# A change to a kernel

A Trainium2 kernel in raw Bass. Each change is traced through the code before it is run; then its result is given, and at the end why.

## The inputs

From the reference program:

~~~python
D_MODEL = 2048
BATCH = 1
SEQ = 256
DEPTH = 1
MIX_WIDTH = D_MODEL
DIFF_WIDTH = MIX_WIDTH // 2
MLA_WIDTH = MIX_WIDTH - DIFF_WIDTH
DIFF_HEAD_DIM = 64
DIFF_V_DIM = 2 * DIFF_HEAD_DIM
DIFF_HEADS = DIFF_WIDTH // DIFF_V_DIM
DIFF_ROT_DIM = DIFF_HEAD_DIM // 4
ROPE_THETA = 500000.0
LAMBDA_INIT_STD = 0.1
MLA_V_DIM = 128
MLA_HEADS = MLA_WIDTH // MLA_V_DIM
MLA_NOPE_DIM = 128
MLA_ROPE_DIM = 64
MLA_ROPE_THETA = 10000.0
Q_LORA_RANK = D_MODEL // 4
KV_LORA_RANK = D_MODEL // 8
D_FF = 4 * D_MODEL
Q_BLOCK = 128
NORM_EPS = 1e-6
N_MOD = 6
DIFF_Q_COLS = DIFF_HEADS * 2 * DIFF_HEAD_DIM
DIFF_K_COLS = DIFF_HEADS * 2 * DIFF_HEAD_DIM
DIFF_V_COLS = DIFF_HEADS * DIFF_V_DIM
IN_COLS = DIFF_Q_COLS + DIFF_K_COLS + DIFF_V_COLS + Q_LORA_RANK + KV_LORA_RANK + MLA_ROPE_DIM
HEAD_DIM = 128
MOBA_HEADS = 8
MOBA_BLOCK = 256
MOBA_TOPK = 3
DSA_HEADS = 8
IDX_HEADS = 16
IDX_DIM = 64
DSA_TOPK_MAX = 256
D_FF_2 = 4 * D_MODEL
ROPE_THETA_2 = 10000.0
Q_CHUNK = 32
RMS_EPS = 1e-6
def setup_inputs(seed=0):
    out = dict(first_inputs(seed))
    for name, value in second_inputs(seed + 1).items():
        if name != "x":
            out[name + "_2"] = value
    return out
def setup_inputs(seed=0):
    import zlib
    import numpy as np
    out = dict(_drawn_inputs(seed))
    spreads = {}
    factors = {'g_norm_mix': 5.476,
     'lambda_q1': 3.966,
     'lambda_k1': 5.527,
     'lambda_q2': 8.0,
     'lambda_k2': 8.0,
     'g_diff_sub': 4.765,
     'g_q_a': 8.0,
     'g_kv_a': 6.742,
     'g_norm_ffn': 2.827,
     'g_pre_mix_2': 2.905,
     'g_post_mix_2': 16.339,
     'g_pre_ffn_2': 49.662,
     'g_post_ffn_2': 89.151}
    for name, (base, spread) in spreads.items():
        noise = np.random.default_rng([zlib.crc32(name.encode()), seed]).standard_normal(out[name].shape)
        drawn = base * np.exp(spread * noise) if base else spread * noise
        out[name] = __import__('jax').numpy.asarray(drawn.astype(out[name].dtype))
    for name, factor in factors.items():
        out[name] = (out[name] * factor).astype(out[name].dtype)
    return out
~~~

## The kernel

This version passes the check below. Parts that the changes do not touch are left out, as marked.

~~~python
from contextlib import ExitStack
import numpy as np
import concourse.bass as bass
from concourse import mybir
ALU = mybir.AluOpType
ACT = mybir.ActivationFunctionType
AX = mybir.AxisListType
F32 = mybir.dt.float32
F32R = mybir.dt.float32r
I32 = mybir.dt.int32
P = 128
D = 2048
S = 256
QT = S // P
KT = D // P
EPS = 1e-6
HEADS = 8
# ... lines 18 to 22 left out
LAMBDA_INIT = 0.2
# ... lines 24 to 30 left out
CK = 2
NC = 512
CHUNK = CK * NC
FULL, HALF = KT // CK, KT // CK // 2
RAW, SPLIT = 4, 4
MIDDLE = 4
START = 4
ADA = 2
# ... lines 39 to 45 left out
    first, chunk, group = {}, 0, 0
    for name, groups, chunks in phases:
        first[name] = (chunk, group)
        chunk, group = chunk + chunks, group + groups
    first["end"] = (chunk, group)
    return first
def constants():
    def turn(dim, half, width=P):
# ... lines 54 to 79 left out
    at, n = {}, 0
    for name, m in parts:
        at[name] = (n, n + m.shape[1])
# ... lines 83 to 97 left out
def build(nc, A, out, at):
# ... lines 99 to 108 left out
    with ctx:
        def sb(name, shape, dt=F32):
            return ctx.enter_context(nc.sbuf_tensor(name, shape, dt))
        def sem(name):
            return ctx.enter_context(nc.semaphore(name))
        xT = sb("xT", [P, KT, S])
        acts = sb("acts", [P, KT, 2 * S], F32R)
# ... lines 116 to 120 left out
        consts = sb("consts_sb", [P, at["inv_d"][1]])
        vecs = sb("vecs", [P, VECS])
        mods = sb("mods", [P, 2 * N_MOD * KT])
        silu = sb("silu", [P, 3 * KT])
# ... lines 125 to 130 stand in the diff
        work = sb("work", [P, 7, 4 * S])
        with nc.sbuf_tensor("proj", [P, 56, S], F32) as proj:
            pass
        y = sb("y", [P, KT, S])
        f_acts = sb("f_acts", [P, KT, 2 * S], F32R)
        ps = ctx.enter_context(nc.psum_tensor("ps", [P, 8, 512], F32))
# ... lines 137 to 139 left out
        ident, ones = const("ident"), const("ones")
# ... lines 141 to 143 left out
        v_st = work[:, 2, :].rearrange("p (t n) -> p t n", n=NC)
        scores = [work[:, 3 + t, :].rearrange("p (j n) -> p j n", n=S) for t in range(QT)]
        pT = work[:, 5:7, :].rearrange("p t (j n) -> p t j n", n=S)
        ada_acc = lambda a: work[:, 2 * a:2 * a + 2, :].rearrange("p a n -> p (a n)")
# ... lines 148 to 153 stand in the diff
        pos_i = cross[0:1, 0, :].bitcast(I32)
        pos_f = cross[0:1, 1, :]
        pos = work[:, 4, 0:S]
        ang = [work[:, 4, (1 + k) * S:(2 + k) * S] for k in range(3)]
        norm_tmp = proj[:, 32:48, :]
        sq_sum, sq_piece = proj[:, 48:52, :], [proj[:, 52:56, :], cross]
        start_ring = [proj[:, 16 + 8 * k:24 + 8 * k, :].rearrange("p t n -> p (t n)") for k in range(START)]
        DQ, DK, DV, QL, KL, KPE, VM, QN, QR, KN = 0, 8, 16, 24, 28, 52, 24, 32, 40, 44
        MQ, MK, MV, SQ, SK, SV, QI = 0, 8, 16, 24, 32, 40, 48
        GA, GB = 8, 32
        vtok = lambda tile: proj[:, tile:tile + 8, :].rearrange("p (t a) n -> p t (a n)", t=QT)
        xtok = lambda: proj[:, 0:16, :].rearrange("p (t a) n -> p t (a n)", t=QT)
        consts_landed, x_landed, out_stored = sem("consts_landed"), sem("x_landed"), sem("out_stored")
        raw_landed = [sem(f"raw_landed{i}") for i in range(RAW)]
        start_landed = [sem(f"start_landed{i}") for i in range(START)]
        ada_landed = [sem(f"ada_landed{i}") for i in range(ADA)]
        hi_ready, lo_ready, weights_used = sem("hi_ready"), sem("lo_ready"), sem("weights_used")
        group_out = sem("group_out")
        squared, ff_hi, gate_exp, gate_plus, gated = (sem(n) for n in ("squared", "ff_hi", "gate_exp", "gate_plus", "gated"))
        relued = sem("relued")
        y_summed = sem("y_summed")
        ada_used, acc_cleared, seg_reduced, mod_ready = (sem(n) for n in ("ada_used", "acc_cleared", "seg_reduced", "mod_ready"))
        vecs_turned, vecs_ready, silu_exp, silu_ready = (sem(n) for n in ("vecs_turned", "vecs_ready", "silu_exp", "silu_ready"))
        lam_exp_in, lam_exp, lam_row, lam_spread, lam_ready = (sem(n) for n in ("lam_exp_in", "lam_exp", "lam_row", "lam_spread", "lam_ready"))
        pos_ready, pos_spread, pos_copied, pool_step, angle_ready, sin_ready = (
            sem(n) for n in ("pos_ready", "pos_spread", "pos_copied", "pool_step", "angle_ready", "sin_ready"))
        x_turned, x_ready = sem("x_turned"), sem("x_ready")
        dve_link = sem("dve_link")
        sq_ready, sq_added, sum_ready, sum_spread, normed, n_hi, acts_ready, cols_ready = (
            sem(n) for n in ("sq_ready", "sq_added", "sum_ready", "sum_spread", "normed", "n_hi", "acts_ready", "cols_ready"))
        mean_ready, root_taken = sem("mean_ready"), sem("root_taken")
        x_updated = sem("x_updated")
        turned, rope_step, roped, staged, q_staged, scored, masked, row_max, neg_max, exp_done, inv_sum, second_scaled, probs_ready = (
# ... lines 187 to 193 stand in the diff
        y_turned, y_copied = sem("y_turned"), sem("y_copied")
        PARTS = {first[p][0] + c: k for p, k in (("kvlat", 2), ("qb", 4), ("ki2", 2)) for c in range(FULL)}
        def landed(n):
# ... lines 197 to 210 left out
        split0, count = {}, 0
# ... lines 212 to 219 left out
        def _(sp):
            n_consts = 0
            def load(dst, src):
                sp.dma_start(dst, src).then_inc(consts_landed, 16)
# ... lines 224 to 258 left out
            def loop(phase, w, col, pairs, per=FULL):
                n0 = first[phase][0]
                with sp.Fori(0, pairs) as i:
                    groups(n0, i * (2 * per), w, i * (2 * NC) + col, per)
# ... lines 263 to 281 left out
            loop("out1", tiled["w_out"], 0, 2)
# ... lines 283 to 292 left out
            groups(first["v2a"][0], 0, w, 4 * NC, FULL)
# ... lines 294 to 296 left out
            for c in range(FULL):
                n = first["ki2"][0] + c
                rows = w[:, CK * c:CK * c + CK, 14 * NC:14 * NC + 80]
                chunk(n, 0, (slot(n, 144)[:, :, IDX_DIM:144], rows), (slot(n, 144)[:, :, 0:IDX_DIM], rows[:, :, 0:IDX_DIM]))
            loop("gates", w, 14 * NC + 80, 4)
            loop("moba", tiled["w_moba_out_2"], 0, 2, HALF)
# ... lines 303 to 312 stand in the diff
            step = [0]
            def segment(n0, w, seg):
                half = D // ADA
# ... lines 316 to 324 left out
            def link(ins):
                step[0] += 1
                ins.then_inc(pool_step, 1)
                pool.wait_ge(pool_step, step[0])
# ... lines 329 to 336 left out
            for k, inv in enumerate(("inv_m", "inv_d")):
                link(nc.gpsimd.tensor_scalar(ang[0], pos, const(inv), None, ALU.mult))
                for s, lead in enumerate((0.25, 0.0)):
# ... lines 340 to 343 left out
                    src = ang[0]
                    for c in (c1, c2, c3):
                        link(nc.gpsimd.tensor_scalar(ang[2], ang[1], -c, None, ALU.mult))
                        link(nc.gpsimd.tensor_tensor(a, src, ang[2], ALU.add))
                        src = a
# ... lines 349 to 356 left out
        def _(act):
            def split_chunk(n, d=0):
                if n >= END:
                    return
                act.wait_ge(raw_landed[n % RAW], landed(n) + d * (16 // RAW))
                if n >= SPLIT:
                    act.wait_ge(weights_used, n - SPLIT + 1 + d)
                nc.scalar.activation(hi[n % SPLIT][:, :], raw[n % RAW][:, :], ACT.Copy).then_inc(hi_ready, 1)
            def group(n, g, per=FULL, d=0, dg=0, kind="plain", up=0, dup=0, tile=None):
                for c in range(per):
                    split_chunk(n + c + SPLIT, d)
                if kind == "up":
                    act.wait_ge(acts_ready, split0["ffn" if up < 4 * QUARTERS else "preffn"] + 4)
                    act.wait_ge(squared, up + 1 + dup)
                    nc.scalar.activation(f_acts[:, tile, 0:S], cross[:, :, :], ACT.Copy).then_inc(ff_hi, 1)
                if kind == "gate":
                    act.wait_ge(weights_used, n + per + d)
                    act.wait_ge(group_out, g + dg)
                    nc.scalar.activation(cross[:, :, :], out_banks(g), ACT.Exp, scale=-1.0).then_inc(gate_exp, 1)
# ... lines 376 to 381 left out
            def loop(phase, pairs, per=FULL, kind="plain"):
                n0, g0 = first[phase]
                with act.Fori(0, pairs) as i:
                    for u in range(2):
                        group(n0 + u * per, g0 + u, per, i * (2 * per), i * 2, kind=kind)
            def squared_groups(phase, name, src, g1=0):
                n0, g0 = first[phase]
                for q in range(4):
                    group(n0 + FULL * (g1 + q), g0 + g1 + q)
                    act.wait_ge(group_out, g0 + g1 + q + 1)
                    square(name, q, src)
            roots = [0]
            def root(dst, mean):
                roots[0] += 1
                act.wait_ge(mean_ready, roots[0])
                nc.scalar.activation(dst, mean, ACT.Sqrt).then_inc(root_taken, 1)
# ... lines 398 to 439 left out
            act.wait_ge(acts_ready, split0["qlat"] + 1)
            act.wait_ge(group_out, first["qb"][1])
# ... lines 442 to 450 left out
            act.wait_ge(group_out, first["out1"][1])
            def attention(kind, q0, v0):
                it0, its = KINDS[kind]
                per = 2 if kind == "diff" else 4
                with act.Fori(it0 + 1, it0 + 1 + its) as step:
                    i = step - (it0 + 1)
                    act.wait_ge(group_out, first["out1" if kind in ("diff", "mla") else "gates"][1])
# ... lines 458 to 468 left out
                    for t in range(QT):
                        act.wait_ge(p_turned, i * 2 + (2 * it0 + t + 1))
                        nc.scalar.activation(pT[:, :, 0:per, t * P:(t + 1) * P],
                                             ps[:, 4 + 2 * t:6 + 2 * t, :].rearrange("p k (j n) -> p k j n", n=P)[:, :, 0:per, :],
                                             ACT.Copy).then_inc(pT_ready, 1)
                    act.wait_ge(group_out, first["out1" if kind in ("diff", "mla") else "gates"][1])
                    act.wait_ge(pv_done, step)
                    nc.scalar.activation(proj[:, bass.ds(i * per + q0, per), :],
                                         ps[:, 4:4 + per // 2, :].rearrange("p b (j n) -> p (b j) n", n=S), ACT.Copy).then_inc(o_stored, 1)
# ... lines 478 to 492 stand in the diff
            act.wait_ge(mod_ready, 5)
            norm_split("ffn", shift=3)
            def feed_forward(phase, up0, name, src):
# ... lines 496 to 511 left out
            for q in range(4):
                act.wait_ge(x_updated, q + 1)
# ... lines 514 to 526 left out
            act.wait_ge(group_out, first["gates"][1])
# ... lines 528 to 537 left out
            act.wait_ge(weights_used, first["moba"][0])
# ... lines 539 to 542 left out
            act.wait_ge(group_out, first["o2"][1])
            for q in range(4):
                nc.scalar.activation(acts[:, 4 * q:4 * q + 4, 0:S], proj[:, GA + 4 * q:GA + 4 * q + 4, :], ACT.Copy).then_inc(o_hi, 1)
            squared_groups("o2", "post", y)
            norm_root()
            for q in range(4):
                act.wait_ge(x_updated, 4 + q + 1)
                square("preffn", q, xT)
            norm_root()
            act.wait_ge(mod_ready, 11)
# ... lines 553 to 561 stand in the diff
            links = [0]
            V = nc.vector
            def link(ins):
                links[0] += 1
                ins.then_inc(dve_link, 1)
                dve.wait_ge(dve_link, links[0])
            def split_chunk(n, d=0):
                if n >= END:
                    return
                dve.wait_ge(hi_ready, n + 1 + d)
                V.tensor_tensor(lo[n % SPLIT][:, :], raw[n % RAW][:, :], hi[n % SPLIT][:, :].bitcast(F32), ALU.subtract)\
                    .then_inc(lo_ready, 1)
            def start_ada(u, n, d=None):
                acc = ada_acc(n // KT)
# ... lines 576 to 582 left out
                V.scalar_tensor_tensor(acc, start_ring[u], col, acc, ALU.mult, ALU.add).then_inc(ada_used, ADA)
            def ada(u, n, place, d=0, dcol=None):
# ... lines 585 to 589 left out
                V.scalar_tensor_tensor(part, ada_ring[u][:, :].unsqueeze(1), col, part, ALU.mult, ALU.add).then_inc(ada_used, 1)
            def clear(k, acc, reduced=0):
                if reduced:
                    dve.wait_ge(seg_reduced, reduced)
                V.memset(ada_acc(acc), 0.0).then_inc(acc_cleared, 1)
                dve.wait_ge(acc_cleared, k + 1)
            def finish(seg):
                dve.wait_ge(seg_reduced, seg + 1)
                b = VEC["b_ada"] + seg * KT
                V.tensor_tensor(mods[:, seg * KT:(seg + 1) * KT], ps[:, 5 + seg % 3, 0:KT], vecs[:, b:b + KT], ALU.add).then_inc(mod_ready, 1)
            def group(n, g, per=FULL, d=0, dg=0, tiles=4, adas=(), out=None, middle=None):
                halves = ADA * len(adas)
                for c in range(per):
                    split_chunk(n + c + SPLIT, d)
                    for h in range(c * halves // per, (c + 1) * halves // per):
                        ada(h % ADA, *adas[h // ADA])
                    if middle is not None and c == MIDDLE:
                        middle()
                dve.wait_ge(weights_used, n + per + d)
                out(out_banks(g, tiles))
            def plain(dst):
                def run(left):
                    V.tensor_copy(dst, left).then_inc(group_out, 1)
                return run
            def values(dst):
                def run(left):
                    V.tensor_copy(dst, left.rearrange("p (t j) n -> p t (j n)", t=QT)).then_inc(group_out, 1)
                return run
            def residual(tiles, gate):
                def run(left):
                    for j, tile in enumerate(tiles):
                        last = V.scalar_tensor_tensor(xT[:, tile, :], left[:, j, :], mod(gate, tile), xT[:, tile, :], ALU.mult, ALU.add)
                    last.then_inc(group_out, 1)
                return run
            def up(tile, k, dk):
                def run(left):
                    V.tensor_scalar(cross[:, :, :], left, 0.0, None, ALU.max).then_inc(relued, 1)
                    dve.wait_ge(relued, k + 1 + dk)
                    V.tensor_tensor(cross[:, :, :], cross[:, :, :], left, ALU.mult).then_inc(squared, 1)
                    dve.wait_ge(ff_hi, k + 1 + dk)
                    V.tensor_tensor(f_acts[:, tile, S:2 * S], cross[:, :, :], f_acts[:, tile, 0:S].bitcast(F32), ALU.subtract)\
                        .then_inc(group_out, 1)
                return run
            def down(tile):
                def run(left):
                    V.tensor_tensor(y[:, tile, :], y[:, tile, :], left, ALU.add).then_inc(group_out, 1)
                return run
            def gates(tile, k, dk):
                def run(left):
# ... lines 639 to 641 left out
                    V.reciprocal(proj[:, tile, :], cross[:, :, :]).then_inc(group_out, 1)
                return run
            def times_gate(tile):
                def run(left):
                    V.tensor_tensor(proj[:, tile, :], proj[:, tile, :], left, ALU.mult).then_inc(group_out, 1)
                return run
            def add_gated(tile, other, k, dk):
                def run(left):
                    dve.wait_ge(group_out, first["dsa"][1] + k + dk)
                    V.tensor_tensor(cross[:, :, :], proj[:, other, :], left, ALU.mult).then_inc(gated, 1)
# ... lines 652 to 662 stand in the diff
            def add_squares(name, q):
                dve.wait_ge(sq_ready, piece0[name] + q + 1)
                if q:
# ... lines 666 to 671 left out
            def root(name):
                dve.wait_ge(sum_spread, norm_at[name] + 1)
                inverse_root(ps[:, 4, 0:S], 1.0 / (norm_tiles[name] * P), rstd, rstd2, root_tmp)
            roots = [0]
            def inverse_root(total, share, dst, mean, tmp):
                roots[0] += 1
                V.tensor_scalar(mean, total, share, EPS, ALU.mult, ALU.add).then_inc(mean_ready, 1)
                dve.wait_ge(root_taken, roots[0])
                link(V.reciprocal(dst, dst))
                dve.wait_ge(mean_ready, roots[0])
                link(V.scalar_tensor_tensor(tmp, mean, -0.5, dst, ALU.mult, ALU.mult))
                link(V.tensor_tensor(tmp, tmp, dst, ALU.mult))
                link(V.scalar_tensor_tensor(dst, tmp, 1.5, dst, ALU.add, ALU.mult))
            def norm_split(name, src, scale, shift, tile0=0):
                tiles, p0 = norm_tiles[name], split0[name]
                pieces = [(4 * q, min(4 * q + 4, tiles)) for q in range(-(-tiles // 4))]
                def low(q):
# ... lines 689 to 697 left out
                    last.then_inc(acts_ready, 1)
# ... lines 699 to 705 left out
            vec = lambda name, t: vecs[:, VEC[name] + t:VEC[name] + t + 1]
# ... lines 707 to 714 left out
            def rope(x, cos, sin):
# ... lines 716 to 719 left out
                V.tensor_tensor(cross[:, 0:n, :], rot, spread(sin, n), ALU.mult).then_inc(rope_step, 1)
                V.tensor_tensor(x, x, spread(cos, n), ALU.mult).then_inc(rope_step, 1)
# ... lines 722 to 727 left out
            V.tensor_copy(vecs[:, :], ps[:, 0, 0:VECS]).then_inc(vecs_ready, 1)
# ... lines 729 to 739 left out
            V.tensor_scalar(lam_work[0:1, 133:134], lam_work[0:1, 132:133], -LAMBDA_INIT, None, ALU.add).then_inc(lam_row, 1)
            dve.wait_ge(pos_spread, 1)
            V.tensor_copy(pos, ps[:, 1, 0:S]).then_inc(pos_copied, 1)
            dve.wait_ge(lam_spread, 1)
            V.tensor_copy(neg_lam[:, :], ps[:, 2, 0:1]).then_inc(lam_ready, 1)
# ... lines 745 to 748 left out
            for s in range(2):
                with dve.Fori(0, KT // START - (s == 0)) as i:
                    for u in range(START):
                        start_ada(u, KT * s + START * (s == 0) + u, i)
                if s == 0:
                    for q in range(4):
# ... lines 755 to 767 stand in the diff
                      middle=g and (lambda: rope(proj[:, DQ + 4 * g - 4:DQ + 4 * g, :], cos_d, sin_d)) or None)
            n0, g0 = first["v1"]
            m = 3 * KT
            for u in range(2):
                group(n0 + FULL * u, g0 + u, adas=[(m + 4 * u + k, 2, 0) for k in range(4)], out=values(vtok(DV)[:, :, u * NC:(u + 1) * NC]),
                      middle=None if u else lambda: rope(proj[:, DK + 4:DK + 8, :], cos_d, sin_d))
            group(*first["qlat"], adas=[(m + 8 + k, 2, 0) for k in range(4)], out=plain(proj[:, QL:QL + 4, :]))
            def kv_latent(left):
                V.tensor_copy(proj[:, KL:KL + 2, :], left[:, 0:2, :])
                V.tensor_copy(proj[:, KPE, :], left[:, 2, :]).then_inc(group_out, 1)
# ... lines 778 to 785 left out
            for u in range(4):
                def q_heads(left, u=u):
                    V.tensor_copy(proj[:, QN + 2 * u:QN + 2 * u + 2, :], left[:, 0:2, :])
                    V.tensor_copy(proj[:, QR + u, :], left[:, 2, :]).then_inc(group_out, 1)
# ... lines 790 to 797 left out
            def attention(kind, q0, second0=None, mask=None):
                it0, its = KINDS[kind]
                per = 2 if kind == "diff" else 4
                with dve.Fori(0, its) as i:
                    if second0 is not None:
                        V.tensor_copy(second_st[:, 0:2, :], proj[:, bass.ds(i * 2 + second0, 2), :])
                    V.tensor_copy(q_st[:, 0:per, :], proj[:, bass.ds(i * per + q0, per), :]).then_inc(q_staged, 1)
                    it = i * 2
                    for t in range(QT):
# ... lines 807 to 809 left out
                        if mask is not None:
                            V.tensor_tensor(scores[t], s, spread(mask[t], 4), ALU.add).then_inc(masked, 1)
                            dve.wait_ge(masked, it + (at_t - 2 * KINDS["moba"][0]))
# ... lines 813 to 815 left out
                        V.tensor_scalar(small[:, t, 1, :], small[:, t, 0, :], -SCALE[kind], None, ALU.mult).then_inc(neg_max, 1)
                    for t in range(QT):
# ... lines 818 to 825 left out
                        else:
                            dve.wait_ge(inv_sum, i * 4 + (2 * t + 1))
                            V.tensor_scalar(small[:, t, 3, :], small[:, t, 0, :], neg_lam[:, 0:1], None, ALU.mult).then_inc(inv_sum, 1)
# ... lines 829 to 833 left out
                            for j in (0, 1):
                                last = V.scalar_tensor_tensor(scores[t][:, j, :], scores[t][:, j, :], small[:, t, 0, j:j + 1],
                                                              scores[t][:, j + 2, :], ALU.mult, ALU.add)
                            last.then_inc(probs_ready, 1)
# ... lines 838 to 857 stand in the diff
            for q in range(4):
                group(n0 + FULL * q, g0 + q, adas=[(4 * KT + 4 * q + k, 0, 0) for k in range(4)], out=residual(range(4 * q, 4 * q + 4), 2))
                if q > 0:
# ... lines 861 to 875 left out
            def squared_groups(phase, name, g1, adas, out):
                n0, g0 = first[phase]
                for q in range(4):
                    group(n0 + FULL * (g1 + q), g0 + g1 + q, adas=adas(q), out=out(q))
                    if q > 0:
                        add_squares(name, q - 1)
                total(name, 3)
            dve.wait_ge(acts_ready, split0["ffn"] + 4)
# ... lines 884 to 923 left out
            def rotated_groups(phase, phase_v, q0, v0):
                n0, g0 = first[phase]
                for g in range(4):
                    group(n0 + FULL * g, g0 + g, out=plain(proj[:, q0 + 4 * g:q0 + 4 * g + 4, :]),
                          middle=g and (lambda: rope(proj[:, q0 + 4 * g - 4:q0 + 4 * g, :], cos128, sin128)) or None)
                n0, g0 = first[phase_v]
                for u in range(2):
                    group(n0 + FULL * u, g0 + u, out=values(vtok(v0)[:, :, u * NC:(u + 1) * NC]),
                          middle=None if u else lambda: rope(proj[:, q0 + 12:q0 + 16, :], cos128, sin128))
            rotated_groups("qk2a", "v2a", MQ, MV)
            rotated_groups("qk2b", "v2b", SQ, SV)
            n0, g0 = first["qi2"]
            for u in range(2):
                group(n0 + FULL * u, g0 + u, out=plain(proj[:, QI + 4 * u:QI + 4 * u + 4, :]),
                      middle=(lambda: rope(proj[:, QI:QI + 4, :], cos64, sin64)) if u else None)
# ... lines 939 to 945 left out
            V.tensor_copy(wi[:, :, :], ps[:, 7, 0:QT * IDX_HEADS].rearrange("p (t h) -> p t h", t=QT)).then_inc(wi_copied, 1)
            dve.wait_ge(wi_copied, 1)
            dve.wait_ge(group_out, first["gates"][1])
# ... lines 949 to 952 left out
            dve.wait_ge(o_stored, KINDS["dsa"][0])
            for t in range(QT):
                link(V.tensor_scalar(index[t], causal[t], NEG_INDEX / NEG, None, ALU.mult))
            for b in range(8):
                t, h0 = b // 4, 4 * (b % 4)
                dve.wait_ge(ix_relu, b + 1)
                for j in range(4):
# ... lines 960 to 962 left out
                    V.scalar_tensor_tensor(index[t], [q_st, second_st][b % 2][:, j, :], wi[:, t, h:h + 1], index[t],
                                           ALU.mult, ALU.add).then_inc(ix_summed, 1)
# ... lines 965 to 980 left out
            dve.wait_ge(group_out, first["gates"][1])
            n0, g0 = first["gates"]
            for half, tile0 in enumerate((GA, GB)):
                with dve.Fori(0, 2) as i:
                    for u in range(2):
# ... lines 986 to 1001 stand in the diff
                root(name)
                for q in range(4):
                    tile = slice(4 * q, 4 * q + 4)
# ... lines 1005 to 1007 left out
                    V.tensor_tensor(xT[:, tile, :], xT[:, tile, :], y[:, tile, :], ALU.add).then_inc(x_updated, 1)
# ... lines 1009 to 1017 left out
            dve.wait_ge(acts_ready, split0["preffn"] + 4)
# ... lines 1019 to 1030 left out
        def _(pe):
            M = nc.tensor.matmul
            def free(g, dg=0):
                if g >= 2:
                    pe.wait_ge(group_out, g - 1 + dg)
            def product(h, l, right, out, start, stop):
# ... lines 1037 to 1051 stand in the diff
                    for t in range(CK):
                        k = CK * c + t
                        for j, at in enumerate(places):
                            js = slice(j * P, min((j + 1) * P, width))
                            last = product(h[:, t, js], l[:, t, js], src[:, tile0 + k, :], out[0:js.stop - js.start, at, :],
                                           k == 0 and at % 2 == 0, k == CK * per - 1 and (at % 2 == 1 or at + 1 not in places))
# ... lines 1058 to 1063 stand in the diff
                    M(out(t), xh, hw, start=start, stop=False)
                    M(out(t), xh, lw, start=False, stop=False)
                    last = M(out(t), xl, hw, start=False, stop=stop)
                return last
# ... lines 1068 to 1080 left out
            def loop(phase, pairs, per=FULL, tile0=0, fresh=None):
                n0, g0 = first[phase]
                with pe.Fori(0, pairs) as i:
                    for u in range(2):
                        group(n0 + u * per, g0 + u, per, i * (2 * per), i * 2, tile0=tile0, fresh=fresh if u == 0 else None)
            turns = [0]
            def turn(matrix, x, g):
# ... lines 1088 to 1091 left out
                pe.wait_ge(group_out, g + 1)
# ... lines 1093 to 1096 left out
            def reduce_segment(seg, acc):
                pe.wait_ge(ada_used, ADA * KT * (seg + 1))
                if seg >= 3:
                    pe.wait_ge(mod_ready, seg - 2)
                for t in range(KT):
                    last = M(ps[:, 5 + seg % 3, t:t + 1], ada_acc(acc)[:, t * P:(t + 1) * P], ones[:, 0:1], start=True, stop=True)
                last.then_inc(seg_reduced, 1)
# ... lines 1104 to 1121 left out
            M(ps[:, 1, 0:S], ones[0:1, :], pos_f, start=True, stop=True).then_inc(pos_spread, 1)
            pe.wait_ge(lam_row, 1)
            M(ps[:, 2, 0:1], ones[0:1, :], lam_work[0:1, 133:134], start=True, stop=True).then_inc(lam_spread, 1)
# ... lines 1125 to 1131 left out
                        last = nc.tensor.transpose(ps[:, 4 * t + q, j * P:(j + 1) * P], xtok()[:, t, (4 * q + j) * P:(4 * q + j + 1) * P], ident)
                    last.then_inc(x_turned, 1)
            pe.wait_ge(x_ready, 4 * QT)
            spread_sum("mix")
# ... lines 1136 to 1142 stand in the diff
                value_group(n0 + FULL * u, g0 + u, None if u else lambda: turn("turn_diff", proj[:, DK + 4:DK + 8, :], g0 - 1))
            group(*first["qlat"])
# ... lines 1145 to 1154 stand in the diff
                group(n0 + 2 * u, g0 + u, 2, width=384, places=(0, 1, 2))
            n0, g0 = first["kvb"]
            turn("turn64", proj[:, KPE:KPE + 1, :], first["qb"][1] - 1)
            for u in range(2):
                if u == 1:
                    turn("turn64", proj[:, QR:QR + 4, :], g0 - 1)
                pe.wait_ge(group_out, g0 + 2 * u)
# ... lines 1162 to 1173 left out
            pe.wait_ge(group_out, first["out1"][1])
            def attention(kind, q0, k0):
                it0, its = KINDS[kind]
                per = 2 if kind == "diff" else 4
                with pe.Fori(0, its) as i:
# ... lines 1179 to 1202 left out
                    for j in range(per):
                        for kt in range(QT):
                            last = M(ps[:, 4 + j // 2, (j % 2) * S:(j % 2 + 1) * S], v_st[:, kt, j * P:(j + 1) * P], pT[:, kt, j, :],
                                     start=(kt == 0), stop=(kt == QT - 1))
# ... lines 1207 to 1219 stand in the diff
                with pe.Fori(0, 2) as i:
                    for u in range(2):
                        group(n0 + FULL * u, g0 + u, FULL, dq * (8 * FULL) + i * (2 * FULL), dq * 8 + i * 2, fresh=fresh if u == 0 else None)
# ... lines 1223 to 1233 stand in the diff
                quarter(n0 + 8 * FULL * e, g0 + 8 * e, 0)
            feed_forward("ff1", "ffn")
            spread_sum("final")
# ... lines 1237 to 1239 left out
            def rotated_groups(phase, phase_v, q0, fresh=None):
                n0, g0 = first[phase]
                for g in range(4):
                    group(n0 + FULL * g, g0 + g, fresh=fresh if g == 0 else None,
                          middle=g and (lambda: turn("turn128", proj[:, q0 + 4 * g - 4:q0 + 4 * g, :], g0 + g - 1)) or None)
# ... lines 1245 to 1251 stand in the diff
                group(n0 + FULL * u, g0 + u, middle=(lambda: turn("turn64", proj[:, QI:QI + 4, :], g0)) if u else None)
            n0, g0 = first["ki2"]
            group(n0, g0, width=P + IDX_HEADS, places=(0, 2), middle=lambda: turn("turn64", proj[:, QI + 4:QI + 8, :], g0 - 1))
# ... lines 1255 to 1270 left out
                             start=True, stop=True)
                last.then_inc(ix_scored, 1)
            pe.wait_ge(ix_relu, 8)
# ... lines 1274 to 1284 stand in the diff
            spread_sum("preffn")
# ... lines 1286 to 1294 stand in the diff
_INS = ["x", "c", "positions", "w_ada", "b_ada", "g_norm_mix", "w_in", "lambda_q1", "lambda_k1", "lambda_q2", "lambda_k2",
        "g_diff_sub", "g_q_a", "w_q_b", "g_kv_a", "w_kv_b", "w_out", "g_norm_ffn", "w_ff1", "w_ff2", "g_final", "c_2",
        "w_ada_2", "b_ada_2", "g_pre_mix_2", "g_post_mix_2", "w_in_2", "w_moba_out_2", "w_dsa_out_2", "w_o_2",
        "g_pre_ffn_2", "g_post_ffn_2", "w_ff1_2", "w_ff2_2"]
def kernel(**inputs):
# ... lines 1300 to 1303 left out
    table, at = constants()
# ... lines 1305 to 1313 left out
~~~

## The check

Each version is built for the chip and then run in the instruction-level simulator with its race detector on. The run must end, and the outputs must be finite and agree with the reference within bounds. A version can fail by a data race, a semaphore race, a deadlock, NaN or inf, wrong values, a read of memory that it has not written, or a refusal by the build. The simulator fills memory that was never written with NaN and refuses most reads of bytes that still belong to an earlier tile.

## Change 1, to the kernel above

~~~diff
--- before.py
+++ after.py
@@ -125,6 +125,7 @@
         cols = sb("cols", [P, 8, KT])
         small = sb("small", [P, 2, 4, 4])
         neg_lam = sb("neg_lam", [P, 1])
+        gain = sb("gain", [P, 1])
         tables = sb("tables", [P, 4, S])
         wi = sb("wi", [P, QT, IDX_HEADS])
         top8 = sb("top8", [P, QT, 8])
@@ -148,6 +149,7 @@
         rstd = work[:, 6, 0:S]
         rstd2 = work[:, 6, S:2 * S]
         root_tmp = work[:, 6, 2 * S:3 * S]
+        head_root, head_mean, head_tmp = (work[:, 6, k * HEADS * QT:(k + 1) * HEADS * QT] for k in range(3))
         vec_rows = work[:, 5, 0:512].rearrange("p (k n) -> p k n", n=P)
         lam_rows = work[:, 5, 512:768]
         lam_work = work[:, 5, 768:1024]
@@ -187,7 +189,8 @@
             sem(n) for n in ("turned", "rope_step", "roped", "staged", "q_staged", "scored", "masked", "row_max", "neg_max", "exp_done",
                              "inv_sum", "second_scaled", "probs_ready"))
         p_turned, pT_ready, pv_done, o_stored = (sem(n) for n in ("p_turned", "pT_ready", "pv_done", "o_stored"))
-        dn_sq, dn_sum, dn_normed, dn_hi = (sem(n) for n in ("dn_sq", "dn_sum", "dn_normed", "dn_hi"))
+        dn_sq, dn_sum, dn_diagonal, dn_spread, dn_normed, dn_hi = (
+            sem(n) for n in ("dn_sq", "dn_sum", "dn_diagonal", "dn_spread", "dn_normed", "dn_hi"))
         o_hi, o_split = sem("o_hi"), sem("o_split")
         wi_turned, wi_copied, ix_scored, ix_relu, ix_summed, ix_masked = (
             sem(n) for n in ("wi_turned", "wi_copied", "ix_scored", "ix_relu", "ix_summed", "ix_masked"))
@@ -303,10 +306,11 @@
             loop("dsa", tiled["w_dsa_out_2"], 0, 2, HALF)
             loop("o2", tiled["w_o_2"], 0, 2)
             feed_forward("ff2", tiled["w_ff1_2"], tiled["w_ff2_2"])
-            for t in range(QT):
-                sp.wait_ge(y_copied, 4 * t + 4)
-                sp.dma_start(out[0, t * P:(t + 1) * P, :], xtok()[:, t, :]).then_inc(out_stored, 16)
-            sp.wait_ge(out_stored, 16 * QT)
+            for q in range(4):
+                sp.wait_ge(y_copied, QT * (q + 1))
+                sp.dma_start(out[0][:, q * NC:(q + 1) * NC].rearrange("(t p) n -> p t n", p=P), xtok()[:, :, q * NC:(q + 1) * NC])\
+                    .then_inc(out_stored, 16)
+            sp.wait_ge(out_stored, 16 * 4)
         N_CONSTS = 16 * (1 + sum(len(r) for r in VEC_ROWS) + 4 + 1)
         @block.gpsimd
         def _(pool):
@@ -478,15 +482,18 @@
             act.wait_ge(mod_ready, 4)
             attention("diff", DQ, DV)
             act.wait_ge(o_stored, 4)
-            nc.scalar.activation(work[:, 0:2, :], proj[:, DQ:DQ + 8, :], ACT.Square).then_inc(dn_sq, 1)
-            root(work[:, 2:4, :], work[:, 0:2, :])
-            act.wait_ge(dn_normed, 1)
-            nc.scalar.activation(acts[:, 0:8, 0:S], work[:, 2:4, :], ACT.Copy).then_inc(dn_hi, 1)
+            for h in range(2):
+                nc.scalar.activation(work[:, h, :], proj[:, DQ + 4 * h:DQ + 4 * h + 4, :], ACT.Square).then_inc(dn_sq, 1)
+            root(head_root, head_mean)
+            for h in range(2):
+                act.wait_ge(dn_normed, h + 1)
+                nc.scalar.activation(acts[:, 4 * h:4 * h + 4, 0:S], work[:, 4 + h, :].rearrange("p (j n) -> p j n", n=S), ACT.Copy).then_inc(dn_hi, 1)
             act.wait_ge(o_split, 1)
             attention("mla", QN, VM)
             def split_o(tile, src, m):
                 act.wait_ge(o_stored, m)
-                nc.scalar.activation(acts[:, tile:tile + 8, 0:S], src, ACT.Copy).then_inc(o_hi, 1)
+                for h in range(0, 8, 4):
+                    nc.scalar.activation(acts[:, tile + h:tile + h + 4, 0:S], src[:, h:h + 4, :], ACT.Copy).then_inc(o_hi, 1)
             split_o(8, proj[:, QN:QN + 8, :], 6)
             squared_groups("out1", "ffn", xT)
             norm_root()
@@ -553,9 +560,9 @@
             norm_split("preffn", shift=9)
             feed_forward("ff2", 4 * QUARTERS, "postffn", y)
             norm_root()
-            for t in range(QT):
-                for q in range(4):
-                    act.wait_ge(y_turned, 4 * t + q + 1)
+            for q in range(4):
+                for t in range(QT):
+                    act.wait_ge(y_turned, QT * q + t + 1)
                     nc.scalar.activation(xtok()[:, t, q * 512:(q + 1) * 512], ps[:, 4 * t + q, :], ACT.Copy).then_inc(y_copied, 1)
         @block.vector
         def _(dve):
@@ -652,11 +659,11 @@
                     dve.wait_ge(gated, k + 1 + dk)
                     V.tensor_tensor(proj[:, tile, :], proj[:, tile, :], cross[:, :, :], ALU.add).then_inc(group_out, 1)
                 return run
-            def loop(phase, pairs, out, per=FULL, n_ada=0, m0=0, acc=0):
+            def loop(phase, pairs, out, per=FULL, n_ada=0, m0=0, place=0):
                 n0, g0 = first[phase]
                 with dve.Fori(0, pairs) as i:
                     for u in range(2):
-                        adas = [(m0 + u * n_ada + k, acc, i * (2 * n_ada)) for k in range(n_ada)]
+                        adas = [(m0 + u * n_ada + k, place, i * (2 * n_ada), i * (2 * n_ada)) for k in range(n_ada)]
                         group(n0 + u * per, g0 + u, per, i * (2 * per), i * 2, adas=adas, out=out(i, u))
             def spread(v, n):
                 return v.unsqueeze(1).to_broadcast([P, n, v.shape[1]])
@@ -755,13 +762,13 @@
                         add_squares("mix", q)
                     root("mix")
                     finish(0)
+            clear(2, 0, 1)
+            for n in range(SPLIT):
+                split_chunk(n)
             finish(1)
             dve.wait_ge(mod_ready, 2)
             norm_split("mix", xT, scale_cols(0, "g_norm_mix", 1), lambda t: mod(0, t))
-            clear(2, 0, 2)
             clear(3, 1, 2)
-            for n in range(SPLIT):
-                split_chunk(n)
             dve.wait_ge(sin_ready, 1)
             for g in range(4):
                 group(FULL * g, g, adas=[(2 * KT + 4 * g + k, 0, 0) for k in range(4)], out=plain(proj[:, DQ + 4 * g:DQ + 4 * g + 4, :]),
@@ -838,20 +845,29 @@
             dve.wait_ge(lam_ready, 1)
             dve.wait_ge(group_out, first["out1"][1])
             attention("diff", DQ, DK)
-            flat_o = proj[:, DQ:DQ + 8, :].rearrange("p j n -> p (j n)")
-            half = [work[:, 2 * k:2 * k + 2, :].rearrange("p a n -> p (a n)") for k in range(3)]
             dve.wait_ge(dn_sum, 1)
-            inverse_root(ps[:, 0:4, :].rearrange("p b n -> p (b n)"), 1.0 / P, half[1], half[0], half[2])
-            link(V.tensor_tensor(half[1], half[1], flat_o, ALU.mult))
-            V.tensor_scalar(half[1], half[1], vec("g_diff_sub", 0), 1.0 - LAMBDA_INIT, ALU.mult, ALU.mult).then_inc(dn_normed, 1)
-            dve.wait_ge(dn_hi, 1)
-            V.tensor_tensor(acts[:, 0:8, S:2 * S], work[:, 2:4, :], acts[:, 0:8, 0:S].bitcast(F32), ALU.subtract).then_inc(o_split, 1)
+            inverse_root(ps[:, 0, 0:HEADS * QT], 1.0 / P, head_root, head_mean, head_tmp)
+            for h in range(2):
+                n = HEADS * QT // 2
+                V.tensor_tensor(work[:, 2 + h, :].rearrange("p (c n) -> p c n", n=P), ident.unsqueeze(1).to_broadcast([P, n, P]),
+                                head_root[:, h * n:(h + 1) * n].unsqueeze(2).to_broadcast([P, n, P]), ALU.mult).then_inc(dn_diagonal, 1)
+            link(V.tensor_scalar(gain[:, :], vec("g_diff_sub", 0), 1.0 - LAMBDA_INIT, None, ALU.mult))
+            for h in range(2):
+                dve.wait_ge(dn_spread, h + 1)
+                V.scalar_tensor_tensor(work[:, 4 + h, :], proj[:, DQ + 4 * h:DQ + 4 * h + 4, :].rearrange("p j n -> p (j n)"), gain[:, 0:1],
+                                       ps[:, 1 + 2 * h:3 + 2 * h, :].rearrange("p b n -> p (b n)"), ALU.mult, ALU.mult).then_inc(dn_normed, 1)
+            for h in range(2):
+                dve.wait_ge(dn_hi, h + 1)
+                last = V.tensor_tensor(acts[:, 4 * h:4 * h + 4, S:2 * S], work[:, 4 + h, :].rearrange("p (j n) -> p j n", n=S),
+                                       acts[:, 4 * h:4 * h + 4, 0:S].bitcast(F32), ALU.subtract)
+            last.then_inc(o_split, 1)
             dve.wait_ge(o_split, 1)
             attention("mla", QN, QR)
             def split_o(tile, src, k):
-                dve.wait_ge(o_hi, k + 1)
-                V.tensor_tensor(acts[:, tile:tile + src.shape[1], S:2 * S], src, acts[:, tile:tile + src.shape[1], 0:S].bitcast(F32), ALU.subtract)\
-                    .then_inc(o_split, 1)
+                for h in range(0, src.shape[1], 4):
+                    dve.wait_ge(o_hi, k + h // 4 + 1)
+                    V.tensor_tensor(acts[:, tile + h:tile + h + 4, S:2 * S], src[:, h:h + 4, :],
+                                    acts[:, tile + h:tile + h + 4, 0:S].bitcast(F32), ALU.subtract).then_inc(o_split, 1)
             split_o(8, proj[:, QN:QN + 8, :], 0)
             clear(4, 0)
             n0, g0 = first["out1"]
@@ -986,16 +1002,17 @@
                         v = 4 * half + u
                         group(n0 + v * FULL, g0 + v, FULL, i * (2 * FULL), i * 2, out=gates(bass.ds(i * 8 + (tile0 + 4 * u), 4), v, i * 2),
                               adas=[(9 * KT + 2 * v + k, 0, i * 4, i * 4) for k in range(2)])
-            split_o(0, proj[:, MQ:MQ + 8, :], 1)
-            split_o(8, proj[:, SQ:SQ + 8, :], 2)
-            loop("moba", 2, lambda i, u: times_gate(bass.ds(i * 8 + (GA + 4 * u), 4)), HALF)
+            split_o(0, proj[:, MQ:MQ + 8, :], 2)
+            split_o(8, proj[:, SQ:SQ + 8, :], 4)
+            loop("moba", 2, lambda i, u: times_gate(bass.ds(i * 8 + (GA + 4 * u), 4)), HALF, 1, 10 * KT, 4)
             dve.wait_ge(group_out, first["dsa"][1])
-            loop("dsa", 2, lambda i, u: add_gated(bass.ds(i * 8 + (GA + 4 * u), 4), bass.ds(i * 8 + (GB + 4 * u), 4), u, i * 2), HALF)
+            loop("dsa", 2, lambda i, u: add_gated(bass.ds(i * 8 + (GA + 4 * u), 4), bass.ds(i * 8 + (GB + 4 * u), 4), u, i * 2), HALF,
+                 1, 10 * KT + 4, 4)
             dve.wait_ge(group_out, first["o2"][1])
             for q in range(4):
-                split_o(4 * q, proj[:, GA + 4 * q:GA + 4 * q + 4, :], 3 + q)
-            dve.wait_ge(o_split, 8)
-            squared_groups("o2", "post", 0, lambda q: [(10 * KT + 4 * q + k, 4, 0) for k in range(4)],
+                split_o(4 * q, proj[:, GA + 4 * q:GA + 4 * q + 4, :], 6 + q)
+            dve.wait_ge(o_split, 11)
+            squared_groups("o2", "post", 0, lambda q: [(10 * KT + 8 + 2 * q + k, 4, 0) for k in range(2)],
                            lambda q: plain(y[:, 4 * q:4 * q + 4, :]))
             def post(name, g, seg, k, after=lambda q: None):
                 link(V.tensor_tensor(cols[:, k, :], mods[:, seg * KT:(seg + 1) * KT], vecs[:, VEC[g]:VEC[g] + KT], ALU.mult))
@@ -1037,15 +1054,13 @@
                 M(out, h, right[:, 0:S], start=start, stop=False)
                 M(out, h, right[:, S:2 * S], start=False, stop=False)
                 return M(out, l, right[:, 0:S], start=False, stop=stop)
-            def group(n, g, per=FULL, d=0, dg=0, src=acts, tile0=0, width=NC, places=(0, 1, 2, 3), fresh=None, late=None, middle=None):
+            def group(n, g, per=FULL, d=0, dg=0, src=acts, tile0=0, width=NC, places=(0, 1, 2, 3), fresh=None, middle=None):
                 free(g, dg)
                 out = out_banks(g)
                 for c in range(per):
                     slot = (n + c) % SPLIT
-                    if fresh is not None and CK * c % 4 == 0:
-                        pe.wait_ge(acts_ready, fresh + CK * c // 4 + 1)
-                    if late is not None and CK * c == KT - 4:
-                        pe.wait_ge(group_out, late)
+                    if fresh and CK * c in fresh:
+                        pe.wait_ge(*fresh[CK * c])
                     pe.wait_ge(lo_ready, n + c + 1 + d)
                     h = hi[slot][:, 0:CK * width].rearrange("p (t n) -> p t n", n=width)
                     l = lo[slot][:, 0:CK * width].rearrange("p (t n) -> p t n", n=width)
@@ -1058,6 +1073,8 @@
                     last.then_inc(weights_used, 1)
                     if middle is not None and c == MIDDLE:
                         middle()
+            def normed_pieces(name):
+                return {4 * q: (acts_ready, split0[name] + q + 1) for q in range(4)}
             def value_product(out, k, hw, lw, start, stop):
                 for t in range(QT):
                     xh, xl = acts[:, k, t * P:(t + 1) * P], acts[:, k, S + t * P:S + (t + 1) * P]
@@ -1136,7 +1153,7 @@
             for s in range(2):
                 reduce_segment(s, s)
             for g in range(4):
-                group(FULL * g, g, fresh=0 if g == 0 else None,
+                group(FULL * g, g, fresh=normed_pieces("mix") if g == 0 else None,
                       middle=g and (lambda: turn("turn_diff", proj[:, DQ + 4 * g - 4:DQ + 4 * g, :], g - 1)) or None)
             n0, g0 = first["v1"]
             for u in range(2):
@@ -1145,10 +1162,10 @@
             n0, g0 = first["kvlat"]
             group(n0, g0, width=384, places=(0, 1, 2))
             spread_sum("qlat")
+            for s, acc in ((2, 0), (3, 1)):
+                reduce_segment(s, acc)
             pe.wait_ge(acts_ready, split0["qlat"] + 1)
             spread_sum("kvlat")
-            for s, acc in ((2, 0), (3, 1)):
-                reduce_segment(s, acc)
             pe.wait_ge(acts_ready, split0["kvlat"] + 1)
             n0, g0 = first["qb"]
             for u in range(4):
@@ -1207,13 +1224,19 @@
                     last.then_inc(pv_done, 1)
                     pe.wait_ge(o_stored, i + (it0 + 1))
             attention("diff", DQ, DK)
-            pe.wait_ge(dn_sq, 1)
-            for b in range(4):
-                last = M(ps[:, b, :], ones, work[:, b // 2, (b % 2) * 512:(b % 2 + 1) * 512], start=True, stop=True)
+            for h in range(2):
+                pe.wait_ge(dn_sq, h + 1)
+                for c in range(HEADS * QT // 2):
+                    at = h * HEADS * QT // 2 + c
+                    last = M(ps[:, 0, at:at + 1], work[:, h, c * P:(c + 1) * P], ones[:, 0:1], start=True, stop=True)
             last.then_inc(dn_sum, 1)
+            for h in range(2):
+                pe.wait_ge(dn_diagonal, h + 1)
+                for b in range(2):
+                    last = M(ps[:, 1 + 2 * h + b, :], ones, work[:, 2 + h, b * 512:(b + 1) * 512], start=True, stop=True)
+                last.then_inc(dn_spread, 1)
             attention("mla", QN, KN)
-            pe.wait_ge(o_split, 2)
-            loop("out1", 2)
+            loop("out1", 2, fresh={0: (o_split, 1), 8: (o_split, 2), 12: (o_split, 3)})
             spread_sum("ffn")
             reduce_segment(4, 0)
             def quarter(n0, g0, dq, fresh=None, last=False):
@@ -1223,11 +1246,11 @@
                 with pe.Fori(0, 2) as i:
                     for u in range(2):
                         group(n0 + (4 + u) * FULL, g0 + 4 + u, FULL, dq * (8 * FULL) + i * (2 * FULL), dq * 8 + i * 2, src=f_acts,
-                              late=dq * 8 + (g0 + 4) if u == 0 else None)
+                              fresh={KT - 4: (group_out, dq * 8 + (g0 + 4))} if u == 0 else None)
             def feed_forward(phase, name):
                 n0, g0 = first[phase]
                 with pe.Fori(0, QUARTERS - 1) as q:
-                    quarter(n0, g0, q, split0[name])
+                    quarter(n0, g0, q, normed_pieces(name))
                 if phase == "ff1":
                     reduce_segment(5, 0)
                 e = QUARTERS - 1
@@ -1245,7 +1268,7 @@
                 n1, g1 = first[phase_v]
                 for u in range(2):
                     value_group(n1 + FULL * u, g1 + u, None if u else lambda: turn("turn128", proj[:, q0 + 12:q0 + 16, :], g1 - 1))
-            rotated_groups("qk2a", "v2a", MQ, split0["premix"])
+            rotated_groups("qk2a", "v2a", MQ, normed_pieces("premix"))
             rotated_groups("qk2b", "v2b", SQ)
             n0, g0 = first["qi2"]
             for u in range(2):
@@ -1274,11 +1297,9 @@
             attention("dsa", SQ, SK)
             pe.wait_ge(o_stored, 10)
             loop("gates", 4)
-            pe.wait_ge(o_split, 4)
-            loop("moba", 2, HALF)
-            loop("dsa", 2, HALF, 8)
-            pe.wait_ge(o_split, 8)
-            loop("o2", 2)
+            loop("moba", 2, HALF, fresh={0: (o_split, 4), 4: (o_split, 5)})
+            loop("dsa", 2, HALF, 8, fresh={0: (o_split, 6), 4: (o_split, 7)})
+            loop("o2", 2, fresh={4 * q: (o_split, 8 + q) for q in range(4)})
             spread_sum("post")
             for s, acc in ((9, 0), (10, 2)):
                 reduce_segment(s, acc)
@@ -1286,9 +1307,9 @@
             feed_forward("ff2", "preffn")
             spread_sum("postffn")
             reduce_segment(11, 0)
-            pe.wait_ge(x_updated, 12)
-            for t in range(QT):
-                for q in range(4):
+            for q in range(4):
+                pe.wait_ge(x_updated, 8 + q + 1)
+                for t in range(QT):
                     for j in range(4):
                         last = nc.tensor.transpose(ps[:, 4 * t + q, j * P:(j + 1) * P], xT[:, 4 * q + j, t * P:(t + 1) * P], ident)
                     last.then_inc(y_turned, 1)
~~~

### Trace

1. The diff, hunk by hunk.
- `gain` [P,1] is added, plus `head_root`, `head_mean`, `head_tmp` on `work[:, 6, 0:48]`.
- Semaphores `dn_diagonal` and `dn_spread` are added.
- SP: the output is stored in four column blocks instead of two token blocks (`y_copied`, `out_stored`).
- ACT: diff-head squares, copies and `split_o` go in halves (`dn_sq`, `dn_hi`, `o_hi`).
- ACT: the final copies into `xtok()` run q outer, t inner.
- DVE: `loop` passes `place` and a column offset; `clear(2, 0, 1)` and the first splits move ahead of `finish(1)`.
- DVE: the diff norm uses per-token roots and a diagonal; `split_o` goes in fours.
- DVE: segment 10 is spread over moba, dsa and o2.
- PE: `fresh` becomes a dict; `reduce_segment` 2 and 3 move before the kvlat sum; sums go to bank 0, spreads to banks 1-4; waits on `o_split` become per piece; the last transposes wait `x_updated` 8+q+1.

2. Diff-head sums. For h=0, c=0..7 the stationary operand is `work[:, 0, c*P:(c+1)*P]`, moving `ones[:, 0:1]`, into columns 0..7 of bank 0; h=1 fills 8..15. Each matmul is its own start/stop group, so the bit clearing over the bank described in the Trainium skill's PSUM page changes no stored data. Column 2j+t holds head j, token half t, matching the (j n) order of `proj`. Closed.

3. Is the spread right, and do its banks collide? `work[:, 2+h, :]` holds ident times the root of column c; `ones` transposed times it gives root[n,c] on all partitions. h=0 fills banks 1-2, h=1 banks 3-4. DVE reads `ps[:, 1:3, :]` after `dn_spread` 1 while PE may write 3-4: different banks. Bank 4's last ACT read precedes `o_stored` 4, hence `dn_sq`, hence this write. Both DVE inputs are legal: one from SBUF, one from PSUM. `gain` is written under `link` before use. The `work` rows were read by PE attention, which `dn_sum` follows. Closed; the MLA attention's first waits on PE are left out.

4. `o_split` counts: diff 1; the MLA split 2,3; MQ 4,5; SQ 6,7; o2 8..11. out1 waits at k=0,8,12 for 1,2,3; moba 4,5; dsa 6,7; o2 8..11. `o_hi`: 1,2 for k=0; 3,4 for k=2; 5,6 for k=4; 7..10 for `6 + q`. All agree. Before o2 writes `y`, DVE still waits `o_split` 11.

5. Segment 10: moba gives 10*KT+u+2i (0..3), dsa 4..7, o2 8+2q+k (8..15): sixteen in order. With per=4 and two halves, c=1 uses slot 0 and c=3 slot 1. The accumulator at place 4 must be cleared before moba. No `clear` stands between the start of the gates and o2, where the old code first used it, so the clear already precedes the gates. The loads are in Pool's `segment`, outside the weight queue. Closed.

6. Start: `clear(2, 0, 1)` overwrites accumulator 0 after `seg_reduced` 1, the reduction of segment 0 that read it. Does the earlier `split_chunk(n)` stall DVE before `norm_split("mix")`? It needs `hi_ready` 1..4 from ACT; ACT's place for those first splits is in left-out lines. Open but not decidable. The moved reductions use banks 7 and 5 and wait `ada_used` 96 and 128; where DVE issues the last of these is also left out.

7. Final output counts. PE increments `y_turned` with q outer, t inner; ACT waits `QT * q + t + 1`, and SP `QT * (q + 1)`. These agree, and 16 * 4 matches four stores. Transposes for q read `xT` tiles 4q..4q+3 after `x_updated` 9+q, exactly the tiles then updated.

8. What memory does ACT write, and who still reads it? `xtok()` is `proj[:, 0:16, :]`. The allocation reads `with nc.sbuf_tensor("proj", ...) as proj:` with body `pass`, followed by `y = sb("y", ...)` and `f_acts`. The proj space is released at once, so `y` and `f_acts` are laid over it: y 16 KiB on tiles 0..15, f_acts 32 KiB on tiles 16..47. Check by space: xT 16, acts 32, work 28, proj 56, y 16, f_acts 32 is 180 KiB; four slots each of raw, hi and lo, with 1024 four-byte columns per chunk, add 48 if they are that wide, giving 228 KiB. The SBUF page gives 224 KiB active, about 208 usable. Sharing is therefore needed, and DVE's wait for `o_split` 11 before writing `y` fits it.

9. Run the last phase. DVE, q=0: `V.tensor_tensor(xT[:, tile, :], xT[:, tile, :], y[:, tile, :], ALU.add).then_inc(x_updated, 1)` reads y tiles 0..3 and raises `x_updated` to 9. PE passes `pe.wait_ge(x_updated, 8 + q + 1)`, transposes for t=0 and t=1, and raises `y_turned` to 2. ACT then copies:
- q=0, t=0 into `xtok()[:, 0, 0:512]`, proj tiles 0,1: y tiles already used.
- q=0, t=1 into `xtok()[:, 1, 0:512]`, proj tiles 8,9: y tiles 8,9.
DVE reads y tiles 8..11 only at q=2, whose `x_updated` value is 11. ACT's chain to that copy is `y_turned` 2, from `x_updated` 9. The ACT lines from `norm_root()` to the copy are printed with no other wait, and DVE waits for no `y_copied`.

10. Could the order be saved elsewhere? The old `pe.wait_ge(x_updated, 12)` placed every copy after every DVE read of `y`; its removal leaves nothing. q=1, t=1 writes tiles 10,11 after only `x_updated` 10, q=2 at 11 writes tiles 12,13 (t=1), still read by q=3. q=3 is safe. The lines inside `post` that are left out cannot move the read: the printed add itself takes `y[:, tile, :]`.

11. Weighing. The diff norm, the split counts and the added segment work close; the early splits remain unseen. The fault is the output copy into memory shared with `y`: an ACT write and a DVE read with no semaphore between them, on every schedule as far as ordering goes. If ACT ran first, values would also be wrong, but the race detector should report the unordered pair. The forecast is a data race at the final copies.

Verdict before the run: it fails with a data race (chance of passing: 6 in 100).

### Result

The version failed with a data race.

~~~text
RaceCondition: Single-core race (core 0)
WRITE(proj) without proper synchronization with prior op WRITE(y) which is DVE instruction #2058, but this WRITE is only synchronized with DVE instructions through #2052.
Prior Instruction I-8801 : DVE TensorScalarPtr out=[dt.float32@y_set+2048:[[4096, 128], [1, 256]]] in=[dt.float32@y_set+2048:[[4096, 128], [1, 256]], dt.float32@cols_set+88:[[128, 128], [1, 1]], dt.float32@work_set+6144:[[7168, 128], [1, 256]]] op0=AluOpType.mult reverse0=False op1=AluOpType.mult reverse1=False apply_transpose=False is_tensor_scalar_addr=False is_scalar_tensor_tensor=True is_tensor_tensor_scan=False negate_second_output=False 
Current Instruction I-4822 : ACT Activation wait:S[y_turned]>=2 out=[dt.float32@proj_set+2048:[[14336, 128], [1, 512]]] in=[dt.float32@ps_set+2048:[[4096, 128], [1, 512]], 0, 1, 0] func=ActivationFunctionType.Copy  update:S[y_copied]++1
~~~

## Trying a fix

Steps 8 to 10 found this fault. The unordered ACT write at `proj_set+2048` is the copy for q=0, t=1, tile 8, released by `y_turned` 2. DVE #2058 writes the same offset of `y`, past #2052. A repair must part the output staging from `y`; restoring the wait for `x_updated` 12 would undo the piecewise output.

~~~diff
--- before.py
+++ after.py
@@ -166,4 +166,5 @@
         vtok = lambda tile: proj[:, tile:tile + 8, :].rearrange("p (t a) n -> p t (a n)", t=QT)
         xtok = lambda: proj[:, 0:16, :].rearrange("p (t a) n -> p t (a n)", t=QT)
+        otok = lambda: proj[:, 16:32, :].rearrange("p (t a) n -> p t (a n)", t=QT)
         consts_landed, x_landed, out_stored = sem("consts_landed"), sem("x_landed"), sem("out_stored")
         raw_landed = [sem(f"raw_landed{i}") for i in range(RAW)]
@@ -309,5 +310,5 @@
             for q in range(4):
                 sp.wait_ge(y_copied, QT * (q + 1))
-                sp.dma_start(out[0][:, q * NC:(q + 1) * NC].rearrange("(t p) n -> p t n", p=P), xtok()[:, :, q * NC:(q + 1) * NC])\
+                sp.dma_start(out[0][:, q * NC:(q + 1) * NC].rearrange("(t p) n -> p t n", p=P), otok()[:, :, q * NC:(q + 1) * NC])\
                     .then_inc(out_stored, 16)
             sp.wait_ge(out_stored, 16 * 4)
@@ -564,5 +565,5 @@
                 for t in range(QT):
                     act.wait_ge(y_turned, QT * q + t + 1)
-                    nc.scalar.activation(xtok()[:, t, q * 512:(q + 1) * 512], ps[:, 4 * t + q, :], ACT.Copy).then_inc(y_copied, 1)
+                    nc.scalar.activation(otok()[:, t, q * 512:(q + 1) * 512], ps[:, 4 * t + q, :], ACT.Copy).then_inc(y_copied, 1)
         @block.vector
         def _(dve):
~~~

Tiles 16 to 31 of `proj` lie past `y` and under the first half of `f_acts`. The last matmuls on `f_acts` precede the final transposes on PE, and its DVE writes precede `x_updated` 9, so `y_turned` orders both before the copies. `norm_tmp` and the square pieces in `proj` start at tile 32 or later. Space and counts stay unchanged. A left-out late user of these tiles, or wrong values that the race hid, remains a modest risk. Chance of passing: 90 in 100.

The patched version passed the check.

The run confirms that the reported pair is gone and that counts and values pass; the patched version was not run on a chip. The patch cures the fault: the copies and the stores use tiles that `y` does not cover, with no wait added. Each column block can still leave early, so nothing of the change is given up. The try's sentence that a repair must part the output staging from `y` is too strong. A layout that put column block q into tiles 4q to 4q+3 would, in the printed lines, write only `y` tiles whose last add `x_updated` 8+q+1 already covers; it was not run. The choice of tiles 16 to 31 rests partly on left-out lines, in which another late user could stand; the pass speaks against one, in the simulator only.

## Why change 1 failed

The rule comes from the code: `y` and `f_acts` are allocated after the `proj` block closes, so names that look separate share bytes, and a write through one needs an order against the last use through the other. Before the change, `pe.wait_ge(x_updated, 12)` put every copy after all of DVE's use of `y`. A chip could be harmed: the Trainium skill's overview calls unsynchronised access by parallel engines a real hazard. Wrong values there were not run.

The trace in hindsight. The forecast of a data race was right; steps 8 and 9 decided it, by the overlay and the copy into tiles 8 and 9.

The reported pair is the ACT write against DVE's in-place write of `y` tile 8, in a left-out line, which the trace did not name; the read it named is also unordered.

Step 9's "DVE waits for no `y_copied`" rested partly on left-out lines; the message supports it.

Step 6's doubt over the early splits is settled for the simulator: the failing run got past them, and the patched version keeps them unchanged and passes. Step 3's left-out attention waits are settled likewise.

To carry over. When one wait for a whole loop is split into waits per piece, map each early write onto the bytes of every buffer laid over the same space, and check that the wait covers the last use of those bytes, not only of the operand it was split for.
